# A change to a kernel

A Trainium2 kernel in Tile. Each change is traced through the code before it is run; then its result is given, and at the end why.

## The inputs

From the reference program:

~~~python
D_MODEL = 1024
BATCH = 1
SEQ = 1024
DEPTH = 1
DEC_BATCH = 8
DEC_SEQ = 1
PAST_LEN = 1024
PAGE_SIZE = 128
N_MEM = 256
NSA_HEADS = 8
NSA_KV_HEADS = 2
NSA_GROUP = NSA_HEADS // NSA_KV_HEADS
HEAD_DIM = 64
CMP_BLOCK = 32
CMP_STRIDE = 16
SEL_BLOCK = 64
SEL_TOP = 16
WINDOW = 512
Q_BLOCK = 128
N_KV_SLOTS = 4
FORCE_BONUS = 1e4
GLA_HEADS = 4
GLA_DK = 64
GLA_DV = 128
GLA_GATE_RANK = 16
GLA_GATE_TAU = 16.0
GLA_CHUNK = 64
X_HEADS = 4
X_HEAD_DIM = 128
N_BUCKETS = 32
MAX_DISTANCE = 128
D_FF = 2816
CONV_W = 3
N_BRANCH = 3
EPS = 1e-6
NEG_INF = -1e30
TINY = 1e-30
NSA_QW = NSA_HEADS * HEAD_DIM
NSA_KVW = 6 * NSA_KV_HEADS * HEAD_DIM
NSA_GW = 3 * NSA_HEADS
GLA_KW = GLA_HEADS * GLA_DK
GLA_VW = GLA_HEADS * GLA_DV
X_W = X_HEADS * X_HEAD_DIM
IN_SIZES = (NSA_QW, NSA_KVW, NSA_GW, GLA_KW, GLA_KW, GLA_VW, GLA_GATE_RANK, GLA_VW, X_W, N_BRANCH * D_MODEL)
D_IN = sum(IN_SIZES)
kernel_name = 'nsa_gla_memory_hybrid_step'
~~~

The reference program's inputs, by name, type and shape:

~~~text
x_prompt: float32 [1, 1024, 1024]
x_sample: float32 [8, 1, 1024]
cache_kv: float32 [80, 128, 4, 2, 64]
cache_win: float32 [8, 512, 2, 2, 64]
state_gla: float32 [8, 4, 64, 128]
state_conv: float32 [8, 2, 2816]
cache_mem: float32 [8, 256, 2, 4, 128]
page_table: int32 [8, 8]
mem_prompt: float32 [1, 256, 1024]
g_mix: float32 [1024]
w_in: float32 [1024, 6440]
g_nsa_q: float32 [64]
g_nsa_k: float32 [3, 64]
cmp_k_pe: float32 [32, 64]
cmp_k_w1: float32 [32, 64, 64]
cmp_k_w2: float32 [64, 64]
cmp_v_pe: float32 [32, 64]
cmp_v_w1: float32 [32, 64, 64]
cmp_v_w2: float32 [64, 64]
rel_bias: float32 [32, 8]
w_gla_gate: float32 [16, 256]
b_gla_gate: float32 [256]
g_gla_o: float32 [128]
g_mem: float32 [1024]
w_mem_kv: float32 [1024, 1024]
g_x_q: float32 [128]
g_x_k: float32 [128]
w_nsa_out: float32 [512, 1024]
w_gla_out: float32 [512, 1024]
w_x_out: float32 [512, 1024]
w_o: float32 [1024, 1024]
g_ffn: float32 [1024]
w_up: float32 [1024, 5632]
conv_w: float32 [3, 2816]
conv_b: float32 [2816]
w_down: float32 [2816, 1024]
~~~

## The kernel

This version passes the check below. Parts that the changes do not touch are left out, as marked.

~~~python
from contextlib import ExitStack
import numpy as np
import concourse.bass as bass
import concourse.tile as tile
from concourse import mybir
FT = mybir.dt.float32
FR = mybir.dt.float32r
I32 = mybir.dt.int32
AF = mybir.ActivationFunctionType
OP = mybir.AluOpType
AX = mybir.AxisListType
PSUM = bass.MemoryType.PSUM
DRAM = bass.MemoryType.DRAM
P = 128
D = 1024
S = 1024
NB = 8
# ... lines 18 to 31 stand in the diff
FT_N = FF // P
XS = 128 ** -0.5
C_Q, C_KV, C_G, C_GQ, C_GK, C_GV, C_LR, C_R, C_XQ, C_M = (
    0, 512, 1280, 1304, 1560, 1816, 2328, 2344, 2856, 3368)
SW = 1602
W_SEL, W_WIN, W_CMP = 0, 1025, 1538
def _bucket(rel):
    n = np.maximum(rel, 0)
    nf = np.maximum(n, 1).astype(np.float32)
    large = 16 + (np.log(nf / np.float32(16)) / np.float32(np.log(8.0)) * np.float32(16)).astype(np.int32)
    return np.where(n < 16, n, np.minimum(large, 31))
def _onehot(rel, ok):
    rel = np.asarray(rel).reshape(-1)
    ok = np.broadcast_to(np.asarray(ok).reshape(-1), rel.shape)
    m = np.zeros((33, rel.size), np.float32)
    m[np.where(ok, _bucket(rel), 32), np.arange(rel.size)] = 1.0
    return m
def _const_tables():
    f = {}
    p = np.arange(P)
    f["id"] = np.eye(P)
    f["mhalf"] = np.full((P, 64), -0.5)
    f["edge"] = np.where(p[None, :] > p[:, None], 0.0, NEG)
    f["glam"] = (p[:, None] <= p[None, :])
    f["gm"] = (p[:, None] // 4 == p[None, :] // 4)
    f["ohb"] = np.zeros((P, P))
# ... lines 58 to 61 left out
    f["xd"] = np.broadcast_to(np.eye(NB, 32).reshape(1, -1), (P, NB * 32))
    f["m2"] = np.stack([(p % 32) // 8 == 0, (p % 32) // 8 == 1], 1)
    f["hm"] = (p[:, None] % 8 == np.arange(8)[None, :])
    j = np.arange(17)
    f["blk"] = np.broadcast_to(j, (P, 17))
    f["forced"] = np.broadcast_to(np.where((j == 0) | (j >= 15), 1e4, 0.0), (P, 17))
    c = np.arange(P)
    ov = (c[:, None] * 16 < j[None, :] * 64 + 64) & (c[:, None] * 16 + 32 > j[None, :] * 64)
    f["ovl"] = ov & (c < 63)[:, None]
    f["s4"] = (p[:, None] % 32 == np.arange(32)[None, :])
    f["vc"] = (p >= 31)[:, None]
    f["mod8"] = (p % 8)[:, None]
    f["one"] = np.ones((P, 1))
    off, cols = {}, 0
    for k, a in f.items():
        off[k] = (cols, a.shape[1])
        cols += a.shape[1]
    big = np.concatenate([np.asarray(a, np.float32) for a in f.values()], 1)
    jj, cc = np.meshgrid(np.arange(16), np.arange(64), indexing="ij")
    sel = _onehot(1024 - (16 * cc + jj), True)
    j8, c8 = np.meshgrid(np.arange(8), np.arange(64), indexing="ij")
    wi = 8 * c8 + j8
    win = _onehot(512 - wi, wi > 0)
    cmp_ = _onehot(993 - 16 * np.arange(64), np.arange(64) < 63)
    new = _onehot(np.zeros(1, np.int64), True)
    dec = np.concatenate([sel, new, win, new, cmp_], 1)
    assert dec.shape[1] == SW
    p0, k = np.meshgrid(np.arange(16), np.arange(127), indexing="ij")
    rel = p0 + 977 - 16 * k
    cx = _onehot(rel, rel >= 0)
    rel = 255 - np.arange(383)
    near = _onehot(rel, rel >= 0)
    far = _onehot(np.full(1, 200), True)
    assert (_bucket(np.arange(113, 2000)) == 31).all()
    oh = np.concatenate([dec, cx, near, far], 1)
    return big, off, oh
_BIG, _OFF, _OH = _const_tables()
O_CX, O_NEAR, O_FAR = SW, SW + 2032, SW + 2032 + 383
N_OH = _OH.shape[1]
# ... lines 101 to 122 stand in the diff
    wp = ctx.enter_context(pool("wp"))
    dp = ctx.enter_context(tc.tile_pool(name="dp", bufs=1, space=DRAM))
    pd = ctx.enter_context(tc.tile_pool(name="pd", bufs=2, space=PSUM))
    pt = ctx.enter_context(tc.tile_pool(name="pt", bufs=2, space=PSUM))
    ps = ctx.enter_context(tc.tile_pool(name="ps", bufs=3, space=PSUM))
    po = ctx.enter_context(tc.tile_pool(name="po", bufs=1, space=PSUM))
    def bank_d():
        return pd.tile([P, 512], FT, name="bd")
    def bank_t():
        return pt.tile([P, 512], FT, name="bt")
# ... lines 133 to 136 left out
    cb = cp.tile([P, _BIG.shape[1]], FT, name="cb")
# ... lines 138 to 142 left out
    def tr(out, in_):
        k, m = in_.shape
        if m > 64:
            PE.transpose(out, in_, ident[:k, :k])
        else:
            PE.matmul(out, in_, ident[:k, :k], start=True, stop=True)
# ... lines 149 to 155 left out
    def pcopy(out, in_):
        G.tensor_scalar(out, in_, 1.0, 0.0, op0=OP.mult, op1=OP.add)
    def rstd_of(pl, ss, n, dim):
        v = pl.tile([P, n], FT, name=f"rv{n}", bufs=2)
        r = pl.tile([P, n], FT, name=f"rr{n}", bufs=2)
        k = ss.shape[0]
        V.tensor_scalar(v[:k], ss, 1.0 / dim, EPS, op0=OP.mult, op1=OP.add)
        G.tensor_tensor(r[:k], v[:k], C("mhalf")[:k, :n], op=OP.pow)
# ... lines 164 to 166 left out
        V.tensor_tensor(lo, src, hi.bitcast(FT), op=OP.subtract)
    def weights(kt, fill):
        raw = wp.tile([P, 1024], FT, name="wraw", bufs=3)
        hi = wp.tile([P, 1024], FR, name="whi", bufs=2)
        lo = wp.tile([P, 1024], FR, name="wlo", bufs=2)
        fill(raw.rearrange("p (k m) -> p k m", m=P)[:, :kt])
# ... lines 173 to 175 left out
    def mm3(out, w, ah, al, kt):
        n, last = 0, 3 * kt - 1
        for k in range(kt):
            for a, b in ((w[0], ah), (w[0], al), (w[1], ah)):
                PE.matmul(out, a[:, k], b(k), start=n == 0, stop=n == last)
                n += 1
    def dense(kt, fill, ah, al, evac, chunks=(0, 1, 2), bank=None):
        w = weights(kt, fill)
# ... lines 184 to 189 left out
    def dense_cm(jobs, ah, al):
        ws = [weights(8, fill) for fill, _ in jobs]
        for c, (c0, c1) in enumerate(CHS):
            for w, (_, evac) in zip(ws, jobs):
# ... lines 194 to 199 left out
    def bcast(pl, name, ap, n):
        t = pl.tile([P, n], FT, name=name)
        SY.dma_start(t, bass.AP(tensor=ap.tensor, offset=ap.offset, ap=[[0, P], [1, n]]))
        return t
    def norm_block(pl, xt, k, gb, hi, lo, t0):
# ... lines 205 to 210 left out
        for h in range(2):
# ... lines 212 to 215 left out
            split(hi[:, 4 * h:4 * h + 4, t0:t0 + k], lo[:, 4 * h:4 * h + 4, t0:t0 + k], bv)
# ... lines 217 to 243 left out
    o_rows_s = A["rows_s"].rearrange("b t s k d -> (b t) (s k d)")
    o_win = A["win_p"].rearrange("b t s k d -> (b t) (s k d)")
    o_win_s = A["win_s"].rearrange("b t s k d -> b t (s k d)")
    o_mem = A["mem_kv_p"].rearrange("b (i p) s h d -> (b i) p (s h d)", p=P)
    w_in = A["w_in"].rearrange("(k p) m -> p k m", p=P)
    hctx = ExitStack()
    hp = hctx.enter_context(pool("hp"))
    h_hi = hp.tile([P, 8, NT], FR, name="h_hi")
    h_lo = hp.tile([P, 8, NT], FR, name="h_lo")
    w1 = hp.tile([P, 2, 8, 2, 64], FT, name="w1")
    w2 = hp.tile([64, 2, 64], FT, name="w2")
    hh = lambda k: h_hi[:, k]
    hl = lambda k: h_lo[:, k]
    def fill_steps():
        def raw_copy(scale=1.0):
            return lambda o, b: SC.activation(o, b, AF.Copy, scale=scale)
        def silu2(o, b):
            SC.activation(o, b, AF.Tanh, scale=0.5)
            V.scalar_tensor_tensor(o, o, 1.0, b, op0=OP.add, op1=OP.mult)
        jobs = []
        row = 0
        for c0, n, fn in ((C_XQ, 4, raw_copy()), (C_GQ, 2, raw_copy(0.125)), (C_GK, 2, raw_copy()),
                          (C_GV, 4, raw_copy()), (C_R, 4, silu2)):
            for i in range(n):
                jobs.append((c0 + i * P, d_z, row, fn))
                row += 1
        for i in [br * 8 + m for br in (2, 1, 0) for m in range(8)]:
            jobs.append((C_M + i * P, d_g, i, lambda o, x: SC.activation(o, x, AF.Tanh, scale=0.5)))
        ws = weights(8, colfill(A["w_in"], jobs[0][0]))
        for n, (c0, dst, row, fn) in enumerate(jobs):
            w = ws
            for c, (t0, t1) in enumerate(CHS):
# ... lines 276 to 284 stand in the diff
                fn(st, b)
# ... lines 286 to 292 stand in the diff
    ap_ = actx.enter_context(pool("ap"))
    kvT = [ap_.tile([P, NT], FT, name=f"kvT{i}") for i in range(6)]
    with pool("xp") as xp:
        gmix = bcast(xp, "gmix", A["g_mix"], D)
        for i in range(9):
            xt = xp.tile([P, D], FT, name="xt", bufs=3)
            k = P if i < 8 else NB
            SY.dma_start(xt[:k], xsrc[i] if i < 8 else xdec)
            norm_block(xp, xt, k, gmix, h_hi, h_lo, i * P)
    SY.dma_start(cb[:, 192:], A["big"][:, 192:])
    SY.dma_start(gqb, bass.AP(tensor=A["g_nsa_q"].tensor, offset=0, ap=[[0, P], [1, 64]]))
    V.tensor_scalar(gqb, gqb, 0.125, None, op0=OP.mult)
    SY.dma_start(gkb, bass.AP(tensor=A["g_nsa_k"].tensor, offset=0, ap=[[0, P], [64, 3], [1, 64]]))
    SY.dma_start(bfar, bass.AP(tensor=A["rel_bias"].tensor, offset=31 * 8, ap=[[0, P], [1, 8]]))
    with pool("bt") as bt_:
# ... lines 308 to 314 left out
        for c0 in range(0, n, 512):
            w = min(512, n - c0)
            b = bank_s()
            PE.matmul(b[:8, :w], rb, oh[:, c0:c0 + w], start=True, stop=True)
# ... lines 319 to 321 left out
    def cmp_weights(pl):
        pn = pl.tile([32, P], FT, name="pen")
        for s, nm in enumerate("kv"):
            src = A[f"cmp_{nm}_w1"]
            for r in range(2):
                SY.dma_start(w1[:, s, :, r], bass.AP(tensor=src.tensor, offset=r * 65536,
# ... lines 328 to 331 left out
        V.tensor_scalar(w2, w2, 0.5, None, op0=OP.mult)
# ... lines 333 to 337 left out
        for s in range(2):
            for r in range(2):
                for jp in range(8):
                    PE.matmul(b[:1, s * 64:(s + 1) * 64], pe[:, s * 16 + r * 8 + jp:s * 16 + r * 8 + jp + 1], w1[:, s, jp, r],
# ... lines 342 to 348 left out
    def mem_kv():
        with pool("xa") as xa:
            gxk = bcast(xa, "gxk", A["g_x_k"], P)
            gmem = bcast(xa, "gmem", A["g_mem"], D)
            mt_hi = xa.tile([P, 8, 256], FR, name="mt_hi")
            mt_lo = xa.tile([P, 8, 256], FR, name="mt_lo")
# ... lines 355 to 360 left out
            for half in range(2):
                mb = [bank_s(), bank_s()]
                for kk in range(4):
                    raw = wp.tile([P, 1024], FT, name="wraw", bufs=3)
                    hi = wp.tile([P, 1024], FR, name="whi", bufs=2)
                    lo = wp.tile([P, 1024], FR, name="wlo", bufs=2)
# ... lines 367 to 369 left out
                    for i in range(2):
                        for k2 in range(2):
                            k = 2 * kk + k2
                            for x, (aa, ww) in enumerate(((mt_hi, hi), (mt_lo, hi), (mt_hi, lo))):
                                PE.matmul(mb[i], aa[:, k, i * P:(i + 1) * P], ww[:, k2 * 512:(k2 + 1) * 512],
# ... lines 375 to 388 left out
    for i in range(2, 6):
        fill, evac = kvjob(i)
        dense(8, fill, hh, hl, evac)
# ... lines 392 to 394 left out
        def qfill(raw, g=g):
            for kv in range(2):
                h = kv * 4 + g
                SY.dma_start(raw[:, :, kv * 64:kv * 64 + 64], w_in[:, :, h * 64:h * 64 + 64])
        dense(8, qfill, hh, hl, lambda c, cs, b, g=g: SC.activation(qT[g][:, cs], b, AF.Copy))
    smT = ap_.tile([P, NT], FT, name="smT")
    def small(raw):
        V.memset(raw, 0.0)
        SY.dma_start(raw[:, :, 0:24], w_in[:, :, C_G:C_G + 24])
# ... lines 404 to 415 stand in the diff
            tr(dst, kvT[s][:, ts])
        sq = atx.tile([P, 256], FT, name="ksq", bufs=2)
        SC.activation(sq[:k, :128], b1[:k, 256:384], AF.Square)
        SC.activation(sq[:k, 128:], b2[:k, :128], AF.Square)
        ss = atx.tile([P, 4], FT, name="kss", bufs=2)
        V.tensor_reduce(ss[:k], sq[:k].rearrange("p (a d) -> p a d", d=64), axis=AX.X, op=OP.add)
        r = rstd_of(atx, ss[:k], 4, 64)
        row = atx.tile([P, 768], FT, name="krow", bufs=3)
        SC.activation(row[:k, :256], b1[:k, :256], AF.Copy)
# ... lines 425 to 446 left out
        for a in range(8):
            V.scalar_tensor_tensor(qn[:k, a * 64:a * 64 + 64], bq[:k, a * 64:a * 64 + 64], r[:k, a:a + 1],
                                   gqb[:k], op0=OP.mult, op1=OP.mult)
        SY.dma_start(d_q[ts] if i < 8 else d_dec[:, 768:], qn[:k])
        bg = bank_t()
        PE.matmul(bg[:k, :24], smT[:24, ts], ident[:24, :24], start=True, stop=True)
        gsrc = bg[:k, :24].rearrange("p (h x) -> p h x", x=3)
        gdst = gates[:k, i].rearrange("p (h x) -> p h x", x=3)
        SC.activation(gdst[:, :, 0:2], gsrc[:, :, 1:3], AF.Tanh, scale=0.5)
# ... lines 456 to 463 stand in the diff
        for s in range(2):
            for kv in range(2):
                xT = pl.tile([P, 8, P], FT, name="xT", bufs=2)
                for jh in range(2):
                    Xs = X(s, kv, jh)
                    b = bank_t()
                    bvw = b[:, :4 * k].rearrange("p (a c) -> p a c", c=k)
                    for a in range(4):
                        tr(bvw[:, a], Xs[:k, a * P:(a + 1) * P])
                    copy(xT[:, 4 * jh:4 * jh + 4, :k], bvw)
                for jp in range(8):
                    PE.matmul(hv[:, 2 * s + kv], w1[:, s, jp].rearrange("p r e -> p (r e)"), xT[:, jp, :k],
# ... lines 476 to 485 left out
        V.tensor_scalar(ux, ux, 0.044715, 1.0, op0=OP.mult, op1=OP.add)
        V.tensor_tensor(ux, ux, hx, op=OP.mult)
        SC.activation(ux, ux, AF.Tanh, scale=0.7978845608028654)
        V.scalar_tensor_tensor(hx, ux, 1.0, hx, op0=OP.add, op1=OP.mult)
        ob = bank_s()
        for s in range(2):
            for kv in range(2):
                o = (2 * s + kv) * 64
                PE.matmul(ob[:k, o:o + 64], hid[:, 2 * s + kv, :k], w2[:, s], start=True, stop=True)
# ... lines 495 to 500 left out
    def nsa():
# ... lines 502 to 504 left out
        kcT = n0.tile([P, 2, 64], FR, name="kcT")
        kT = n0.tile([P, 2, 2, S], FR, name="kT")
# ... lines 507 to 510 left out
        with pool("nk") as nk_:
            for i in range(8):
# ... lines 513 to 515 left out
                ks = nk_.tile([P, 4, 2, 64], FR, name="ks", bufs=2)
# ... lines 517 to 524 left out
            SY.dma_start(nb_, bass.AP(tensor=d_near.tensor, offset=d_near.offset + 127,
                                      ap=[[382, P], [P * 383, 8], [1, 256]]))
            for h in range(8):
                SY.dma_start(cbi[:, h], bass.AP(tensor=d_cx.tensor, offset=d_cx.offset + h * 8 * 2032 + 7,
# ... lines 529 to 540 left out
            kcs = nk_.tile([64, 2, 2, 64], FR, name="kcs")
# ... lines 542 to 544 left out
                tr(b[:, kv * 64:kv * 64 + 64], kcs[:, kv].rearrange("p a d -> p (a d)").bitcast(FT))
            SC.activation(kcT.rearrange("p a c -> p (a c)"), b[:, :128], AF.Copy)
        npl = nctx.enter_context(pool("np"))
        ring = npl.ring(28 * 1024 + 512, name="pring")
        prev = None
        for qb in range(8):
            for gp in range(2):
                qn = npl.tile([P, 4, 2, 64], FT, name="aq", bufs=2)
                for dup in range(2):
                    SY.dma_start(qn[:, :, dup], d_q[qb * P:(qb + 1) * P, gp * 256:(gp + 1) * 256].rearrange(
# ... lines 555 to 568 stand in the diff
    def nsa_group(npl, ring, qn, qb, gp, kT, kcT, vS, vc2, nb_, cbi, ebi):
        qt = npl.tile([P, 2, 4, P], FR, name="qt", bufs=2)
        b = bank_t()
        for i in range(4):
            tr(b[:, i * P:(i + 1) * P], qn[:, i].rearrange("p u d -> p (u d)"))
        split(qt[:, 0], qt[:, 1], b.rearrange("p (i t) -> p i t", t=P))
        mx = npl.tile([P, 4, 3], FT, name="mx", bufs=3)
        nm = npl.tile([P, 4, 3], FT, name="nm", bufs=3)
        sm = npl.tile([P, 4, 3], FT, name="sm", bufs=3)
        rs = npl.tile([P, 4, 3], FT, name="rs", bufs=3)
# ... lines 579 to 587 left out
        def scores(i, ops):
            used, bank, seen = 512, None, {}
            cnt = {br: sum(1 for x in ops if x[0] == br) for br, *_ in ops}
            for br, kap, dst, bias in ops:
                w = dst.shape[-1]
# ... lines 593 to 596 left out
                for x in range(2):
                    PE.matmul(sp, qt[:, x, i], kap, start=x == 0, stop=x == 1)
                seen[br] = seen.get(br, 0) + 1
# ... lines 600 to 613 left out
        def rescale(t, i, br):
            G.tensor_scalar(t, t, rs[:, i, br:br + 1], 1.0, op0=OP.mult, op1=OP.mult)
        def out_blocks(br, n, k0, tiles, first):
            for kb in range(n):
# ... lines 618 to 623 left out
                for kv in range(2):
                    PE.matmul(ob[kv * 64:kv * 64 + 64, :256], vS[:, br, k0 + kb, kv * 64:kv * 64 + 64], pT[:, kv],
# ... lines 626 to 628 left out
        for i in range(4):
# ... lines 630 to 632 left out
            Ss.append(t)
            ops = []
            for c0 in range(0, nf, 512):
                w = min(512, nf - c0)
                ops.append((0, kT[:, 0, kv, c0:c0 + w], t[:, c0:c0 + w], bfar[:, h:h + 1].to_broadcast([P, w])))
            ops.append((0, kT[:, 0, kv, nf:nk * P], t[:, nf:], nb_[:, h, 256 - nn * P:]))
# ... lines 639 to 644 left out
        yield
        e = 1 if qb >= 4 else 0
        wf = (nw - nn - e) * P
        for i in range(4):
# ... lines 649 to 651 left out
            Sw.append(t)
            ops = []
            if e:
                ops.append((1, kT[:, 1, kv, w0 * P:w0 * P + P], t[:, :P], ebi[:, h]))
            u0 = (7 - qb) * 8
            ops.append((2, kcT[:, kv], pc[:, kv, g2], cbi[:, h, u0:u0 + 64]))
            if wf:
                ops.append((1, kT[:, 1, kv, (w0 + e) * P:(w0 + e) * P + wf], t[:, e * P:e * P + wf],
                            bfar[:, h:h + 1].to_broadcast([P, wf])))
            ops.append((1, kT[:, 1, kv, nf:nk * P], t[:, e * P + wf:], nb_[:, h, 256 - nn * P:]))
# ... lines 662 to 672 left out
        yield
        out_blocks(0, nk, 0, Ss, True)
        yield
# ... lines 676 to 681 left out
        for g2 in range(2):
            for kv in range(2):
                PE.matmul(ob[kv * 64:kv * 64 + 64, g2 * P:(g2 + 1) * P],
# ... lines 685 to 690 left out
    def nsa_decode(dn):
# ... lines 692 to 695 left out
        for t in range(4):
            SY.dma_start(pti[:, t:t + 1], bass.AP(tensor=A["page_table"].tensor, offset=16 * t,
# ... lines 698 to 706 left out
        SY.dma_start(rb[:32], bass.AP(tensor=A["rel_bias"].tensor, offset=0, ap=[[8, 32], [0, 4], [1, 8]]))
        bias = dn.tile([R, SW], FT, name="dbias")
        for c0 in range(0, SW, 256):
# ... lines 710 to 713 left out
            PE.matmul(b[:R, :w], rb.rearrange("p a h -> p (a h)"), ohd[:, :w], start=True, stop=True)
# ... lines 715 to 733 left out
        for t in range(4):
            Gt = dn.tile([P, 16, 4, 128], FT, name="Gt")
            G.indirect_dma_start(out=Gt.rearrange("p j s f -> p (j s f)"), out_offset=None, in_=crow,
                                 in_offset=bass.IndirectOffsetOnAxis(ap=idx[:, t:t + 1], axis=0))
            Wt = dn.tile([P, 8, 2, 128], FT, name="Wt")
            SY.dma_start(Wt.rearrange("p j s f -> p (j s f)"), cwin[2 * t:2 * t + 2].rearrange("b c f -> (b c) f"))
            for b2 in range(2):
                SY.dma_start(bass.AP(tensor=o_win_s.tensor, offset=o_win_s.offset + ((2 * t + b2) * 512 + 7) * 256,
                                     ap=[[8 * 256, 63], [1, 2048]]),
                             Wt[b2 * 64 + 1:b2 * 64 + 64].rearrange("p j s f -> p (j s f)"))
                SY.dma_start(o_win_s[2 * t + b2:2 * t + b2 + 1, 0:7].rearrange("b t f -> b (t f)"),
                             Wt[b2 * 64:b2 * 64 + 1, 1:8].rearrange("p j s f -> p (j s f)"))
            def mkX(s, kv, jh, Gt=Gt):
# ... lines 747 to 755 stand in the diff
            kap = [Gt[:, j, 2] for j in range(16)] + [Wt[:, j, 0] for j in range(8)] + [kc]
            vap = [Gt[:, j, 3] for j in range(16)] + [Wt[:, j, 1] for j in range(8)] + [vc]
            pos = [j * 64 for j in range(16)] + [W_WIN + j * 64 for j in range(8)] + [W_CMP]
            for r0 in (0, 16):
                cols = [list(range(j, min(j + 4, 25))) for j in range(r0, min(r0 + 16, 25), 4)]
                KTs = []
                for js in cols:
                    b = bank_t()
                    for x, j in enumerate(js):
                        tr(b[:, x * P:(x + 1) * P], kap[j])
                    KT = dn.tile([P, 4, P], FT, name="KT", bufs=4)
                    copy(KT[:, :len(js)], b[:, :len(js) * P].rearrange("p (x c) -> p x c", c=P))
                    KTs.append(KT)
                sb = bank_s()
                for b2 in range(2):
                    for i, js in enumerate(cols):
                        n = len(js)
                        PE.matmul(sb[32 * i:32 * i + 32, :n * 64].rearrange("p (j c) -> p j c", c=64), qz[:, t, b2],
                                  KTs[i][:, :n, b2 * 64:b2 * 64 + 64], start=b2 == 0, stop=b2 == 1)
                for i, js in enumerate(cols):
                    n = len(js) * 64
                    copy(Sd[:, pos[js[0]]:pos[js[0]] + n], sb[32 * i:32 * i + 32, :n])
            sb = bank_s()
            for x in range(2):
                for b2 in range(2):
                    PE.matmul(sb[:R, x:x + 1], qz[:, t, b2], knT[:, x, 2 * t + b2:2 * t + b2 + 1],
# ... lines 782 to 788 stand in the diff
                V.tensor_scalar(nm[:, br:br + 1], mx[:, br:br + 1], -1.0, None, op0=OP.mult)
                SC.activation(Sd[:, o:o + w], Sd[:, o:o + w], AF.Exp, bias=nm[:, br:br + 1], accum_out=sm[:, br:br + 1])
            def biased(br, o, w):
                V.tensor_tensor_reduce(out=Sd[:, o:o + w], in0=Sd[:, o:o + w], in1=bias[:, o:o + w], scale=1.0,
                                       scalar=-3e38, op0=OP.add, op1=OP.max, accum_out=mx[:, br:br + 1])
            biased(2, W_CMP, 64)
            smax(2, W_CMP, 64)
            pcn = dn.tile([R, 64], FT, name="pcn")
            V.reciprocal(rr[:, 2:3], sm[:, 2:3])
            V.tensor_scalar(pcn, Sd[:, W_CMP:], rr[:, 2:3], None, op0=OP.mult)
# ... lines 799 to 803 left out
            PE.matmul(b[:R, :17], pcT, C("ovl", 64), start=True, stop=True)
            imp = dn.tile([R, 17], FT, name="imp")
            V.tensor_copy(imp, b[:R, :17])
            b = bank_t()
            PE.matmul(b[:R, :17], C("gm", R)[:, :R], imp, start=True, stop=True)
            sc = dn.tile([R, 17], FT, name="sc")
            V.tensor_tensor(sc, b[:R, :17], C("forced", R), op=OP.add)
            mn = dn.tile([R, 2], FT, name="mn_")
            V.tensor_reduce(mn[:, 0:1], sc, axis=AX.X, op=OP.min)
# ... lines 813 to 819 stand in the diff
            smax(1, W_WIN, 513)
            V.tensor_tensor(Sd[:, :1025], Sd[:, :1025], bias[:, :1025], op=OP.add)
            s3 = Sd[:, :1024].rearrange("p (j c) -> p j c", c=64)
            V.tensor_tensor(s3, s3, dm.rearrange("p a b -> p (a b)")[:, None, :].to_broadcast([R, 16, 64]), op=OP.add)
            V.tensor_reduce(mx[:, 0:1], Sd[:, :1025], axis=AX.X, op=OP.max)
            smax(0, 0, 1025)
            b = bank_t()
            PE.matmul(b[:R, :24], C("ohb", NB)[:, 32 * t:32 * t + 32], gates[:NB, 8], start=True, stop=True)
            gt = dn.tile([R, 8, 3], FT, name="gtd")
            V.tensor_tensor(gt, b[:R, :24].rearrange("p (h x) -> p h x", x=3),
                            C("hm", R)[:, :, None].to_broadcast([R, 8, 3]), op=OP.mult)
            gr = dn.tile([R, 3], FT, name="grd")
            V.tensor_reduce(gr, gt.rearrange("p h x -> p x h"), axis=AX.X, op=OP.add)
            V.reciprocal(rr, sm)
            V.tensor_tensor(gr, gr, rr, op=OP.mult)
# ... lines 835 to 841 stand in the diff
                br = 0 if j0 < 16 else (1 if j0 < 24 else 2)
                pdp = dn.tile([R, 4, 2, 64], FT, name="pdp", bufs=2)
                for b2 in range(2):
                    G.tensor_scalar(pdp[:, :n, b2], Sd[:, pos[j0]:pos[j0] + n * 64].rearrange("p (j c) -> p j c", c=64),
                                    g2[:, br, b2:b2 + 1], 1.0, op0=OP.mult, op1=OP.mult)
                b = bank_t()
                for x in range(n):
                    tr(b[:, x * R:(x + 1) * R], pdp[:, x].rearrange("p b c -> p (b c)"))
                pT = dn.tile([P, 4, R], FT, name="dpT", bufs=3)
                copy(pT[:, :n], b[:, :n * R].rearrange("p (x r) -> p x r", r=R))
                for x in range(n):
                    j = j0 + x
                    PE.matmul(ob[32 * x:32 * x + 32, :P], pT[:, x], vap[j],
# ... lines 855 to 858 left out
            for a in range(2):
                PE.matmul(vb[:R, a * P:(a + 1) * P], C("ohb", NB)[:, 32 * t:32 * t + 32],
# ... lines 861 to 868 left out
            PE.matmul(b[:, :R], od, C("s4"), start=True, stop=True)
# ... lines 870 to 873 left out
    def xatt():
        with pool("xk") as xk:
# ... lines 876 to 881 left out
            mk_hi = xk.tile([P, 4, 256], FR, name="mk_hi")
            mk_lo = xk.tile([P, 4, 256], FR, name="mk_lo")
# ... lines 884 to 892 left out
            with pool("xb") as xa:
                xq_hi = xa.tile([P, 4, S], FR, name="xq_hi")
                xq_lo = xa.tile([P, 4, S], FR, name="xq_lo")
                sb = bank_s()
                for h in range(4):
# ... lines 898 to 900 left out
                    SC.activation(xsq, xq, AF.Square)
                    V.tensor_scalar(xq_hi[:, h], xq[:, :S], gxq, None, op0=OP.mult)
                    V.scalar_tensor_tensor(xq_lo[:, h], xq[:, :S], gxq, xq_hi[:, h].bitcast(FT),
                                           op0=OP.mult, op1=OP.subtract)
                    V.tensor_scalar(xqd[:, h], xq[:, S:], gxq, None, op0=OP.mult)
                    V.tensor_copy(xsd[:, h, :NB], xsq[:, S:])
                    for i in range(8):
                        PE.matmul(sb[:, h * 8 + i:h * 8 + i + 1], xsq[:, i * P:(i + 1) * P], C("one"),
                                  start=True, stop=True)
# ... lines 910 to 916 stand in the diff
                        for x in range(2):
                            h = 2 * hf + x
                            o = b[:, x * 256:(x + 1) * 256]
                            for n, (q_, k_) in enumerate(((xq_hi, mk_hi), (xq_hi, mk_lo), (xq_lo, mk_hi))):
                                PE.matmul(o, q_[:, h, i * P:(i + 1) * P], k_[:, h], start=n == 0, stop=n == 2)
                        mx = xa.tile([P, 2], FT, name="xmx", bufs=3)
                        V.tensor_reduce(mx, b.rearrange("p (x m) -> p x m", x=2), axis=AX.X, op=OP.max, negate=True)
                        nm = xa.tile([P, 2], FT, name="xnm", bufs=3)
                        V.tensor_tensor(nm, mx, xr[:, 0:32].rearrange("p (h i) -> p i h", h=4)[:, i, 2 * hf:2 * hf + 2],
# ... lines 926 to 934 left out
                        for x in range(2):
                            G.tensor_scalar(pr[:, x], pr[:, x], rc[:, x:x + 1], 1.0, op0=OP.mult, op1=OP.mult)
# ... lines 937 to 942 left out
                        pts.append(pT)
                    ob = bank_o()
                    for h in range(4):
                        for m in range(2):
                            PE.matmul(ob[:, h * P:(h + 1) * P], mkv[:, m, 512 + h * P:512 + (h + 1) * P],
                                      pts[h // 2][:, h % 2, m], start=m == 0, stop=m == 1)
                    ot = xa.tile([P, 512], FT, name="xot", bufs=2)
                    copy(ot, ob)
                    SY.dma_start(d_o[2].rearrange("(h p) t -> p h t", p=P)[:, :, i * P:(i + 1) * P],
                                 ot.rearrange("p (h t) -> p h t", t=P))
            with pool("xd") as xd:
                xm = C("xd").rearrange("p (b c) -> p b c", c=32)[:, None].to_broadcast([P, 4, NB, 32])
                qz = xd.tile([P, 4, NB, 32], FT, name="xqz")
                V.tensor_tensor(qz, xm, xqd[:, :, :, None].to_broadcast([P, 4, NB, 32]), op=OP.mult)
                vv = xd.tile([P, NB, 2, 512], FT, name="xvv")
# ... lines 958 to 964 stand in the diff
                    kTt = xd.tile([P, 4, 2, P], FT, name="xkT", bufs=2)
                    for m in range(2):
                        tb = bank_t()
                        for h in range(4):
                            tr(tb[:, h * P:(h + 1) * P], kk[:, m, h * P:(h + 1) * P])
                        copy(kTt[:, :, m], tb.rearrange("p (h t) -> p h t", t=P))
                    for h in range(4):
                        PE.matmul(sb[32 * h:32 * h + 32, :256], qz[:, h, b], kTt[:, h].rearrange("p m t -> p (m t)"),
                                  start=b == 0, stop=b == NB - 1)
# ... lines 974 to 988 left out
                for b in range(NB):
                    for m in range(2):
                        for h in range(4):
                            PE.matmul(ob[32 * h:32 * h + 32, :P], pz[:, m, h, b], vv[:, b, m, h * P:(h + 1) * P],
                                      start=b == 0 and m == 0, stop=b == NB - 1 and m == 1)
                on = xd.tile([P, P], FT, name="dxo")
                copy(on, ob[:, :P])
                tb = bank_t()
                tr(tb[:, :P], on)
                V.tensor_copy(odec[:, 2], tb[:, :P].rearrange("p (h c) -> p h c", c=32)[:, :, :NB])
    def gla():
        with pool("gp") as gpl:
# ... lines 1001 to 1014 left out
            for a in range(2):
                for c0, c1 in CHS:
                    b = bank_s()
                    PE.matmul(b[:, :c1 - c0], wg[:, a * P:(a + 1) * P], lrT[:, c0:c1], start=True, stop=True)
# ... lines 1019 to 1049 left out
            Sst = gpl.tile([P, 2, P], FT, name="Sst")
            elast = gpl.tile([P, 2, 8], FT, name="elast")
            for a in range(2):
                for c in range(8):
                    V.tensor_tensor_scan(la[:, a, c * P:(c + 1) * P], ones, la[:, a, c * P:(c + 1) * P], 0.0,
                                         op0=OP.mult, op1=OP.add)
                SC.activation(elast[:, a], la[:, a, :S].rearrange("p (c t) -> p c t", t=P)[:, :, P - 1], AF.Exp)
            qz_ = []
            for i in range(4):
                t = gpl.tile([P, 2, 320], FT, name=f"qz{i}_")
# ... lines 1060 to 1066 stand in the diff
                for a in range(2):
                    cc = la[:, a, c * P:(c + 1) * P]
                    qq = qg[:, a, c * P:(c + 1) * P]
                    kk = kg[:, a, c * P:(c + 1) * P]
                    dm = gpl.tile([P, P], FT, name="dm", bufs=2)
                    c2 = cc.rearrange("p (x t) -> p x t", t=64)
                    V.tensor_tensor(dm.rearrange("p (x t) -> p x t", t=64), c2,
                                    c2[:, :, 31:32].to_broadcast([P, 2, 64]), op=OP.subtract)
                    e1 = gpl.tile([P, 5, P], FT, name="e1", bufs=2)
                    SC.activation(e1[:, 0], dm, AF.Exp)
# ... lines 1077 to 1084 left out
                    G.tensor_tensor(w[:, 0], kk, e1[:, 1], op=OP.mult)
# ... lines 1086 to 1091 left out
                    G.tensor_tensor(w[:, 1], kk, e1[:, 3], op=OP.mult)
                    V.tensor_tensor(w[:, 2, :64], kk[:, :64], e1[:, 4, :64], op=OP.mult)
                    for h2 in range(2):
                        o = (2 * a + h2) * P
                        PE.matmul(ab[:, o:o + 64], w[:, 0], qz[:, h2, :64], start=True, stop=True)
                        PE.matmul(ab[0:64, o + 64:o + P], w[:, 2, :64], qz[:, h2, 256:320], start=True, stop=True)
                        PE.matmul(ab[64:P, o + 64:o + P], w[:, 0, 64:], qz[:, h2, 64:128], start=True, stop=True)
# ... lines 1099 to 1101 left out
                    for h2 in range(2):
                        PE.matmul(ub[h2 * 64:h2 * 64 + 64, a * P:(a + 1) * P], kt_[:, a, h2 * 64:h2 * 64 + 64],
# ... lines 1104 to 1108 left out
                for h in range(4):
                    a, h2 = divmod(h, 2)
                    PE.matmul(ob[:, h * P:(h + 1) * P], att[:, h], vn[:, c, h * P:(h + 1) * P], start=True, stop=c == 0)
                    if c:
                        PE.matmul(ob[:, h * P:(h + 1) * P], qz_[2 * (c % 2) + a][:, h2, 128:256], Sst[:, a],
# ... lines 1114 to 1121 left out
                on = gpl.tile([P, 512], FT, name="gon", bufs=1)
                V.tensor_tensor(on.rearrange("p (h e) -> p h e", e=P), ob.rearrange("p (h e) -> p h e", e=P),
                                r[:, :, None].to_broadcast([P, 4, P]), op=OP.mult)
                tb = bank_t()
                for h in range(4):
                    tr(tb[:, h * P:(h + 1) * P], on[:, h * P:(h + 1) * P])
# ... lines 1128 to 1133 left out
        with pool("gdl") as gdl:
# ... lines 1135 to 1153 left out
            for b in range(NB):
                vb = gdl.tile([P, 2, P], FT, name="vb", bufs=2)
                for h2 in range(2):
                    SY.dma_start(vb[h2 * 64:h2 * 64 + 64],
                                 bass.AP(tensor=d_v.tensor, offset=d_v.offset + b * 512 + h2 * P,
                                         ap=[[0, 64], [256, 2], [1, P]]))
                for a in range(2):
# ... lines 1161 to 1164 left out
                    PE.matmul(ob[r0:r0 + 32, :P], qz[:, a, b], sd[:, b, a], start=b < 4 and a == 0,
                              stop=b >= 4 and a == 1)
            for a in range(2):
                SY.dma_start(A["gla_s"].rearrange("b (a x) d e -> a (x d) b e", a=2)[a], sd[:, :, a])
            r = rstd_heads(gdl, "d", ob[:, :P], P, 1, P)
            on = gdl.tile([P, P], FT, name="don")
            V.tensor_scalar(on, ob[:, :P], r[:, 0:1], None, op0=OP.mult)
            tb = bank_t()
            tr(tb[:, :P], on)
            for h in range(4):
# ... lines 1175 to 1191 stand in the diff
    m_lo = fq.tile([P, 8, NT], FR, name="m_lo")
    with pool("mo", side="right") as mo:
        acc = mo.tile([P, 8, NT], FT, name="acc")
        for n, (br, wname) in enumerate(((2, "w_x_out"), (1, "w_gla_out"), (0, "w_nsa_out"))):
            o_hi, o_lo = [], []
            for h in range(4):
                of = mo.tile([P, NT], FT, name="of", bufs=2)
                SY.dma_start(of[:, :S], d_o[br][h * P:(h + 1) * P])
                V.tensor_copy(of[:, S:], odec[:, br, h])
                o_hi.append(mo.tile([P, NT], FR, name="o_hi", bufs=5))
                o_lo.append(mo.tile([P, NT], FR, name="o_lo", bufs=5))
                split(o_hi[h], o_lo[h], of)
            for m in range(8):
# ... lines 1205 to 1213 left out
                def mevac(c, cs, b, m=m, n=n, tg=tg):
# ... lines 1215 to 1217 left out
                    tmp = mo.tile([P, CW], FT, name="mtmp", bufs=2)[:, :b.shape[-1]]
                    V.scalar_tensor_tensor(tmp, tg[:, cs], 1.0, b, op0=OP.add, op1=OP.mult)
                    G.tensor_tensor(acc[:, m, cs], acc[:, m, cs], tmp, op=OP.add)
# ... lines 1221 to 1226 left out
    with pool("wo", side="right") as wo:
        w_o = A["w_o"].rearrange("(k p) m -> k p m", p=P)
        oh_, ol_ = [], []
        for k in range(8):
            raw = wp.tile([P, 1024], FT, name="wraw", bufs=3)
            SY.dma_start(raw, w_o[k])
            oh_.append(wo.tile([P, D], FR, name=f"oh{k}"))
            ol_.append(wo.tile([P, D], FR, name=f"ol{k}"))
            split(oh_[k], ol_[k], raw)
        gffn = bcast(wo, "gffn", A["g_ffn"], D)
        for i in (8, 0, 1, 2, 3, 4, 5, 6, 7):
# ... lines 1238 to 1241 left out
            for hf in range(2):
# ... lines 1243 to 1245 left out
                for j in range(8):
                    for a_, w_ in ((m_hi, oh_), (m_lo, oh_), (m_hi, ol_)):
                        PE.matmul(b[:k], a_[:, j, ts], w_[j][:, cs], start=n == 0, stop=n == 23)
# ... lines 1249 to 1279 left out
    for gi, grp in enumerate(groups):
        ats = []
        for f in grp:
# ... lines 1283 to 1286 left out
            def gevac(c, cs, b, gx_=gx_, dv=dv):
                n = b.shape[-1] - (NB if c == 2 else 0)
# ... lines 1289 to 1296 left out
            G.tensor_scalar(cv[:, :n], gx_[:, :n], cwt[:, 0, f:f + 1], cwt[:, 3, f:f + 1], op0=OP.mult, op1=OP.add)
# ... lines 1298 to 1300 left out
            a_hi = fp.tile([P, NT], FR, name="a_hi", bufs=5)
            a_lo = fp.tile([P, NT], FR, name="a_lo", bufs=5)
            cvd = cv[:, 2 + S:2 + S + 24].rearrange("p (b x) -> p b x", x=3)[:, :, 0]
            def uevac(c, cs, b, cv=cv, cvd=cvd, a_hi=a_hi, a_lo=a_lo):
                w = b.shape[-1]
                n = w - (NB if c == 2 else 0)
                t = fp.tile([P, CW], FT, name="au", bufs=2)
# ... lines 1308 to 1312 left out
            ats.append((a_hi, a_lo))
        last = gi == len(groups) - 1
# ... lines 1315 to 1320 left out
        if not last:
# ... lines 1322 to 1327 left out
        for k in range(2):
            raw = wp.tile([P, 1024], FT, name="wraw", bufs=3)
            hi = wp.tile([P, 1024], FR, name="whi", bufs=2)
            lo = wp.tile([P, 1024], FR, name="wlo", bufs=2)
            SY.dma_start(raw, wd[:, k])
            split(hi, lo, raw)
            wl.append((hi, lo))
# ... lines 1335 to 1343 left out
        xl = fq.tile([P, 8, NT], FR, name="m_hi").bitcast(FT)
        xe = fq.tile([P, 8, NT], FR, name="m_lo").bitcast(FT)
# ... lines 1346 to 1348 left out
        for c, (c0, c1) in enumerate(CHS):
            cs = slice(c0, c1)
            for m in range(8):
# ... lines 1352 to 1354 left out
                for k in range(2):
                    for w_, a_ in ((0, 0), (0, 1), (1, 0)):
                        PE.matmul(b, wl[k][w_][:, ms], ats[k][a_][:, cs], start=n == 0, stop=n == 5)
                        n += 1
                devac(m, c, cs, b)
            for i in ((0, 1, 2), (3, 4, 5), (6, 7, 8))[c]:
                k = P if i < 8 else NB
                xt = xl[:, i, :D] if i < 8 else xe[:, 0, :D]
                for hf in range(2):
                    b = bank_t()
                    for a in range(4):
                        tr(b[:k, a * P:(a + 1) * P], yacc[:, 4 * hf + a, i * P:i * P + k])
                    V.tensor_tensor(xt[:k, hf * 512:(hf + 1) * 512], xt[:k, hf * 512:(hf + 1) * 512], b[:k], op=OP.add)
                if i < 8:
# ... lines 1369 to 1374 stand in the diff
        "g_x_k", "w_nsa_out", "w_gla_out", "w_x_out", "w_o", "g_ffn", "w_up", "conv_w", "conv_b", "w_down"]
_OUTS = [("y_p", (1, 1024, 1024)), ("y_s", (8, 1, 1024)), ("rows_p", (1, 1024, 4, 2, 64)),
         ("win_p", (1, 512, 2, 2, 64)), ("gla_p", (1, 4, 64, 128)), ("conv_p", (1, 2, 2816)),
         ("mem_kv_p", (1, 256, 2, 4, 128)), ("rows_s", (8, 1, 4, 2, 64)), ("win_s", (8, 512, 2, 2, 64)),
         ("gla_s", (8, 4, 64, 128)), ("conv_s", (8, 2, 2816))]
def build(inputs):
    import concourse.bacc as bacc
    nc = bacc.Bacc("TRN2", target_bir_lowering=False, num_devices=1)
    arrays = {n: np.ascontiguousarray(inputs[n]) for n in _INS}
    arrays["big"], arrays["oh"] = _BIG, _OH
    A = {}
    for n, a in arrays.items():
        A[n] = nc.dram_tensor(f"in_{n}", a.shape, mybir.dt.from_np(a.dtype), kind="ExternalInput").ap()
    for n, shape in _OUTS:
        A[n] = nc.dram_tensor(f"out_{n}", shape, FT, kind="ExternalOutput").ap()
# ... lines 1390 to 1393 left out
def kernel(**inputs):
# ... lines 1395 to 1397 left out
    return tuple(r.results[0][f"out_{n}"] for n, _ in _OUTS)
~~~

## The check

Each version is built for the chip and then run in the instruction-level simulator with its race detector on. The run must end, and the outputs must be finite and agree with the reference within bounds. A version can fail by a data race, a semaphore race, a deadlock, NaN or inf, wrong values, a read of memory that it has not written, or a refusal by the build. The simulator fills memory that was never written with NaN and refuses most reads of bytes that still belong to an earlier tile. Tile gives a tile its slot at its first write; tiles of one tag take their slots in the order in which the code first writes them, while other ready work may be reordered; a deadlock over slots is found when the kernel is built.

## Change 1, to the kernel above

~~~diff
--- before.py
+++ after.py
@@ -18,14 +18,7 @@
 NT = S + NB
 CHS = ((0, 384), (384, 768), (768, NT))
 CW = 384
-LOW = 30000
-T_NAT = 0
-T_NSA = (0, 0, 0, 0)
-T_DEC = (0, 0, 0, 0, 0)
-T_X = 0
-T_XD = 0
-T_GLA = 0
-R_NSA = R_DEC = R_X = R_GLA = 0.0
+FILL = {}
 EPS = 1e-6
 NEG = -1e30
 FF = 2816
@@ -101,22 +94,28 @@
 def body(ctx, tc, A):
     nc = tc.nc
     V, SC, G, TE, SY = nc.vector, nc.scalar, nc.gpsimd, nc.tensor, nc.sync
-    pace = dict(rate=0.0, owed=0.0)
+    pace = dict(on=False, at=0)
+    def pinned(ins):
+        if pace["on"]:
+            tc.keep_in_program_order(ins)
+        return ins
+    def filled():
+        if pace["on"]:
+            tick(FILL.get(pace["at"], 0))
+            pace["at"] += 1
     class PE:
         @staticmethod
         def matmul(out, lhsT, rhs, start, stop):
-            TE.matmul(out, lhsT, rhs, start=start, stop=stop)
-            n = int(np.prod(rhs.shape[1:]))
-            owe(n if rhs.dtype == FR else 4 * n)
+            filled()
+            i = pinned(TE.matmul(out, lhsT, rhs, start=start, stop=stop))
+            if pace["on"]:
+                _LOG.append(i.ins.name)
         @staticmethod
         def transpose(out, in_, idn):
-            TE.transpose(out, in_, idn)
-            owe(2 * idn.shape[1])
-    def owe(cols):
-        pace["owed"] += pace["rate"] * cols
-        while pace["owed"] > 8 * CW:
-            pace["owed"] -= 8 * CW
-            tick()
+            filled()
+            i = pinned(TE.transpose(out, in_, idn))
+            if pace["on"]:
+                _LOG.append(i.ins.name)
     def pool(name, side=None):
         return tc.tile_pool(name=name, bufs=1, side=side, reuse_waits="tile")
     cp = ctx.enter_context(pool("cp"))
@@ -276,9 +275,10 @@
                 b = bank_d()[:, :t1 - t0]
                 for k in range(8):
                     for x, (wi, act) in enumerate(((0, h_hi), (0, h_lo), (1, h_hi))):
-                        TE.matmul(b, w[wi][:, k], act[:, k, t0:t1], start=k == 0 and x == 0, stop=k == 7 and x == 2)
-                    if k in (2, 5):
-                        yield
+                        last = k == 7 and x == 2
+                        pinned(TE.matmul(b, w[wi][:, k], act[:, k, t0:t1], start=k == 0 and x == 0, stop=last))
+                        if not last:
+                            yield
                 if c == 0 and n + 1 < len(jobs):
                     ws = weights(8, colfill(A["w_in"], jobs[n + 1][0]))
                 st = hp.tile([P, CW], FT, name="st", bufs=4)[:, :t1 - t0]
@@ -286,7 +286,7 @@
                 SY.dma_start(dst[row * P:(row + 1) * P, t0:t1], st)
                 yield
     fg = fill_steps()
-    def tick(n=1):
+    def tick(n):
         for _ in range(n):
             next(fg, None)
     actx = ExitStack()
@@ -404,12 +404,12 @@
         SY.dma_start(raw[:, :, 32:48], w_in[:, :, C_LR:C_LR + 16])
     dense(8, small, hh, hl, lambda c, cs, b: SC.activation(smT[:, cs], b, AF.Copy))
     SY.dma_start(d_lr, smT[32:48])
+    pace["on"] = True
     atx = actx.enter_context(pool("at"))
     cmp_weights(atx)
     for i in range(9):
         k = P if i < 8 else NB
         ts = slice(i * P, i * P + k)
-        tick(T_NAT)
         b1, b2 = bank_t(), bank_t()
         for s in range(6):
             dst = b1[:k, s * P:(s + 1) * P] if s < 4 else b2[:k, (s - 4) * P:(s - 3) * P]
@@ -456,8 +456,6 @@
         SC.activation(gdst[:, :, 2], gsrc[:, :, 0], AF.Tanh, scale=0.5)
         V.tensor_scalar(gates[:k, i], gates[:k, i], 1.0, 0.5, op0=OP.add, op1=OP.mult)
     actx.close()
-    with tc.high_priority(offset=-LOW):
-        tick(1000)
     def compress(pl, X, k):
         hb = bank_s()
         hv = hb[:, :4 * k].rearrange("p (a c) -> p a c", c=k)
@@ -555,14 +553,10 @@
                         "p (a d) -> p a d", d=64))
                 g = nsa_group(npl, ring, qn, qb, gp, kT, kcT, vS, vc2, nb_, cbi, ebi)
                 next(g)
-                tick(T_NSA[0])
                 if prev:
                     next(prev, None)
-                tick(T_NSA[1])
                 next(g)
-                tick(T_NSA[2])
                 next(g)
-                tick(T_NSA[3])
                 prev = g
         next(prev, None)
         nctx.close()
@@ -747,9 +741,7 @@
                 X = dn.tile([P, 512], FT, name="Xd", bufs=2)
                 pcopy(X.rearrange("p (j d) -> p j d", d=64), Gt[:, 8 * jh:8 * jh + 8, s, kv * 64:kv * 64 + 64])
                 return X
-            tick(T_DEC[0])
             kc, vps = compress(dn, mkX, P)
-            tick(T_DEC[1])
             vc = dn.tile([P, 128], FT, name="vcd", bufs=2)
             SC.activation(vc, vps, AF.Copy)
             Sd = dn.tile([R, SW], FT, name="Sd")
@@ -782,7 +774,6 @@
                               start=b2 == 0, stop=b2 == 1)
             V.tensor_copy(Sd[:, 1024:1025], sb[:R, 0:1])
             V.tensor_copy(Sd[:, 1537:1538], sb[:R, 1:2])
-            tick(T_DEC[2])
             st = dn.tile([R, 4, 3], FT, name="dst_", bufs=2)
             mx, nm, sm, rr = (st[:, i] for i in range(4))
             def smax(br, o, w):
@@ -813,7 +804,6 @@
             V.scalar_tensor_tensor(imp, sc, mn[:, 0:1], C("blk", R), op0=OP.is_equal, op1=OP.mult)
             V.tensor_reduce(mn[:, 1:2], imp, axis=AX.X, op=OP.max)
             V.tensor_scalar(sc, C("blk", R), mn[:, 1:2], NEG, op0=OP.is_equal, op1=OP.mult)
-            tick(T_DEC[3])
             dm = dn.tile([R, 16, 4], FT, name="dmm")
             V.tensor_copy(dm, sc[:, :16, None].to_broadcast([R, 16, 4]))
             biased(1, W_WIN, 513)
@@ -835,7 +825,6 @@
             g2 = dn.tile([R, 3, 2], FT, name="g2d")
             V.tensor_tensor(g2, gr[:, :, None].to_broadcast([R, 3, 2]), C("m2", R)[:, None, :].to_broadcast([R, 3, 2]),
                             op=OP.mult)
-            tick(T_DEC[4])
             ob = bank_o()
             for j0 in range(0, 25, 4):
                 n = min(4, 25 - j0)
@@ -910,7 +899,6 @@
                     PE.matmul(sb[32 * h:32 * h + 32, 32:33], xsd[:, h], C("one"), start=True, stop=True)
                 xr = rstd_of(xk, sb[:, :33], 33, P)
                 for i in range(8):
-                    tick(T_X)
                     pts = []
                     for hf in range(2):
                         b = bank_s()
@@ -958,7 +946,6 @@
                 sb = bank_o()
                 cm = A["cache_mem"].rearrange("b (m p) s h d -> b p m s (h d)", p=P)
                 for b in range(NB):
-                    tick(T_XD)
                     kk = xd.tile([P, 2, 512], FT, name="xkk", bufs=2)
                     SY.dma_start(kk, cm[b, :, :, 0])
                     SY.dma_start(vv[:, b], cm[b, :, :, 1])
@@ -1060,7 +1047,6 @@
                 V.memset(t, 0.0)
                 qz_.append(t)
             for c in range(8):
-                tick(T_GLA)
                 ab = bank_s()
                 ub = bank_o()
                 kt_ = gpl.tile([P, 2, P], FT, name="kt_", bufs=2)
@@ -1175,17 +1161,13 @@
                 src = tb[:, :P].rearrange("p (m x h) -> p x m h", m=4, h=4)[:, 0:2, :, h]
                 V.scalar_tensor_tensor(odec[:, 1, h].rearrange("p (x m) -> p x m", x=2), src, go,
                                        rd[:, h].rearrange("p (x m) -> p x m", x=2), op0=OP.mult, op1=OP.mult)
-    pace["rate"] = R_NSA
     nsa()
-    pace["rate"] = R_DEC
     with pool("dn") as dn:
         nsa_decode(dn)
-    pace["rate"] = R_X
     xatt()
-    pace["rate"] = R_GLA
     gla()
-    pace["rate"] = 0.0
-    tick(1000)
+    tick(100000)
+    pace["on"] = False
     hctx.close()
     fq = ctx.enter_context(pool("fq"))
     m_hi = fq.tile([P, 8, NT], FR, name="m_hi")
@@ -1369,6 +1351,7 @@
                     SY.dma_start(A["y_p"].rearrange("b (i p) d -> (b i) p d", p=P)[i], xt)
                 else:
                     SY.dma_start(A["y_s"].rearrange("b t d -> (b t) d"), xt[:k])
+_LOG = []
 _INS = ["x_prompt", "x_sample", "cache_kv", "cache_win", "state_gla", "state_conv", "cache_mem", "page_table",
         "mem_prompt", "g_mix", "w_in", "g_nsa_q", "g_nsa_k", "cmp_k_pe", "cmp_k_w1", "cmp_k_w2", "cmp_v_pe",
         "cmp_v_w1", "cmp_v_w2", "rel_bias", "w_gla_gate", "b_gla_gate", "g_gla_o", "g_mem", "w_mem_kv", "g_x_q",
~~~

### Trace

1. The hunks, in the diff's order:
   - Constants: `LOW`, the `T_*` counts and the `R_*` rates go, and `FILL = {}` comes.
   - `body` head: `pace` becomes `on`/`at`; `pinned` calls `tc.keep_in_program_order`. `filled` ticks by `FILL`, and `PE.matmul`/`PE.transpose` call both and append to `_LOG`. `owe` goes.
   - `fill_steps`: its matmuls into a `bank_d()` bank (tag `bd`, two bufs) are pinned, with a yield after each but the last.
   - `tick(n=1)` becomes `tick(n)`.
   - `pace["on"] = True` before pool `at`; `tick(T_NAT)` goes.
   - After `actx.close()`, `with tc.high_priority(offset=-LOW): tick(1000)` goes.
   - The ticks in `nsa`, `nsa_decode`, `xatt` and `gla` go.
   - Tail: the rates go, and after `gla()` come `tick(100000)` and `pace["on"] = False`.
   - `_LOG = []` at module level.

2. Names. `_LOG` and `FILL` are module globals that exist before `body` runs. `tick` is bound after `class PE` is defined, but `filled` calls it only when `pace["on"]` is true, and that is set after `def tick`. Every printed `tick` passes an argument. The name `keep_in_program_order` and the attribute `.ins.name` are not defined in the printed lines. The Trainium skill does not say anything of `keep_in_program_order`, and nothing is rested on them.

3. Can the generator be re-entered? `filled` calls `tick`, which calls `next(fg, None)`. Inside the generator the matmuls go through `TE.matmul`, not `PE.matmul`, and the printed lines of `weights` call only `fill` and tile allocations. A nested `next(fg)` would need a `PE` call inside it, and none is printed. That closes the re-entry.

4. Accumulation with interleaving. A group has 8 * 3 = 24 matmuls: the first has `start` at k=0, x=0, the last `stop` at k=7, x=2. The yields come after matmuls 1 to 23. Foreign work between them would use other banks, because `bank_d` has its own pool `pd`. The PSUM page says a `first_mm` clears only the bank it writes, on the quadrants it writes, so another pool's bank leaves this group's bits alone. In this version no foreign matmul even comes between, as step 5 shows.

5. How much does `filled` run? The first `PE` call with pace on has `at` = 0, so `FILL.get(0, 0)` is 0 and `tick(0)` loops zero times; then `at` is 1. A middle call, say `at` = 1000, again gets 0. The last call gets 0 too. `FILL` is `{}`, and no printed line stores into it. So the generator takes no step from `filled`.

6. Where else does the generator advance? The old version had `tick(1000)` right after `actx.close()`. Its need was 16 + 24 = 40 jobs (4+2+2+4+4 for `d_z`, 24 for `d_g`), times 3 chunks, times 3 yields = 360. One thousand exhausted it, so every write of `d_z` and `d_g` was traced before `nsa()`. That call is removed. The removed ticks in `nsa`, `nsa_decode`, `xatt` and `gla` were zero counts anyway, and the removed rates were 0.0. The one remaining driver is `tick(100000)`, after `gla()`. Need now: 40 * 3 * (23 + 1) = 2880, so it does finish there, before `hctx.close()`.

7. Who writes `d_z` before its readers? The writer is `SY.dma_start(dst[row * P:(row + 1) * P, t0:t1], st)` with `dst` = `d_z`, rows 0 to 15: xq in rows 0 to 3, gq in 4 to 5, gk in 6 to 7, gv in 8 to 11, and the r gate in 12 to 15. All 48 of these DMAs are traced only from `tick(100000)`.

8. Who reads it? `xatt` has, per head, `SC.activation(xsq, xq, AF.Square)` and `V.tensor_scalar(xq_hi[:, h], xq[:, :S], gxq, ...)`. The lines that fill `xq` are left out. The only projection from `C_XQ` printed is the first tuple of `fill_steps`, and it goes to `d_z`. `gla` likewise uses `qg`, `kg` and `vn`, whose projections `C_GQ`, `C_GK` and `C_GV` appear only in that generator. Their loading lines are left out too. The query data for `xatt` therefore has no source other than `d_z`.

9. Question: could scheduling move the writes ahead of the reads? Tile follows dependencies by the order in which accesses are traced. With the read first and the write after, the recorded edge is write-after-read: the late DMA waits for the early read. So order makes the fault certain. For trip h=0 of `xatt` the read of rows 0 to 127 of `d_z` comes when no byte of the DRAM tile has been written.

10. What shows first? `nsa()` and `nsa_decode` take `d_q`, `kvT`-derived rows and caches, written by the natural-layout loop that stays in place, so they are served. Then `xatt` meets `d_z`. The access is a read of memory that was never written; if it were let through, the NaN fill would go on into `xsq` and the scores.

11. Remaining places. `d_g` is read in the `mo` phase, after `tick(100000)`, so its writes are traced first. `st` (four bufs) and the `bd` banks rotate as before. The `wraw`, `whi` and `wlo` tags are used between `gla` and `mo` with the same buffer counts, and `hp` stays open until after the tick. `h_hi` and `h_lo` are still alive there.

12. Weighing. The re-entry, accumulation and lifetime questions close. The certain fault on every schedule is that `xatt` (and after it `gla`) consumes `d_z` before any of its writes is traced. The forecast is a read of unwritten memory. Less likely forms of the same fault are NaN, or a stop in the build over the tile read before its first write or over the unseen pinning call.

Verdict before the run: it reads memory that it has not written, or goes out of bounds (chance of passing: 4 in 100).

### Result

The version produced NaN or inf.

~~~text
NonfiniteError: d_z_90 has 132096 nan elements, 100%
~~~

## Trying a fix

Steps 6 to 10 found it: `d_z` is read in `xatt` before any write is traced. The 132096 NaN elements are 128 * 1032, one full row block, hence 100%. The repair traces the 16 `d_z` jobs, 16 * 3 * 24 = 1152 steps, before `xatt()`.

~~~diff
--- before.py
+++ after.py
@@ -1165,4 +1165,5 @@
     with pool("dn") as dn:
         nsa_decode(dn)
+    tick(16 * len(CHS) * 24)
     xatt()
     gla()
~~~

Each chunk takes 23 yields between matmuls and one after its DMA, so 1152 steps trace every `d_z` write before its readers; `d_g` still finishes before `mo`. The pause falls between chunks, with no `bd` bank open. One prefetched `whi`/`wlo` pair stays held through `xatt` and `gla`, leaving one buffer per tag. A left-out line needing two could deadlock, but no printed line there does, so a pass is likely. Chance of passing: 88 in 100.

The patched version passed the check.

The run confirms the order: 1152 steps, traced ahead of `xatt()`, cure the fault in the simulator; the patched version was not run on a chip. `FILL`, the pinning and the late drain stay, and the late drain now traces the 1728 steps of `d_g`. Given up is any later placing of `d_z` work: table entries that fall in `xatt` or `gla` can move `d_g` steps alone. No run tested a filled table. The feared deadlock over `whi` and `wlo` did not occur.

## Why change 1 failed

Tile takes dependencies from the access history in traced order, so a read waits only for writes traced before it. The earlier kernel was protected by `tick(1000)` after `actx.close()`, more than its 360 steps.

A chip would be harmed too: by the code the reads are traced before any write, so it would compute on whatever the DRAM held (not run).

The trace in hindsight. Steps 5 to 8 decided it, and they hold. The check reported it as nonfinite `d_z`. Step 12 ranked that form too low: "Less likely forms of the same fault are NaN" is false, since NaN was what was reported. Its other form, "a stop in the build", did not occur, so the doubts over `keep_in_program_order` and a DRAM tile read before its first write are settled for this build. The patched version keeps the pinning and passes. The recounts hold: 360 old yields, 2880 new ones, 48 `d_z` DMAs. Steps 8 and 10 rested on the left-out load lines; the message's element count supports them. Step 9's write-after-read edge was inferred.

To carry over. When a change turns up-front work into a generator driven by a table, count the steps that the table's present contents and any explicit drains take before the first reader of each buffer the generator writes. A drain placed after the readers does not supply them.
